# A change to a kernel

A Trainium2 kernel in Tile. Each change is traced through the code before it is run; then its result is given, and at the end why.

## The inputs

From the reference program:

~~~python
D_MODEL = 1024
BATCH = 1
SEQ = 256
DEPTH = 1
ATT_Q_HEADS = 8
ATT_KV_HEADS = 2
ATT_HEAD_DIM = 64
WINDOW = 128
ATT_BLOCK = 128
GLA_HEADS = 4
GLA_DK = 64
GLA_DV = 128
GLA_GATE_RANK = 16
GLA_GATE_NORMALIZER = 16.0
GLA_CHUNK = 64
N_EXPERTS = 32
TOP_K = 4
D_EXPERT = 1024
SWIGLU_LIMIT = 7.0
SWIGLU_ALPHA = 1.702
MOE_BLOCK = 128
NORM_EPS = 1e-6
ATT_WIDTH = ATT_Q_HEADS * ATT_HEAD_DIM
ATT_KV_WIDTH = ATT_KV_HEADS * ATT_HEAD_DIM
GLA_K_WIDTH = GLA_HEADS * GLA_DK
GLA_V_WIDTH = GLA_HEADS * GLA_DV
MIX_WIDTH = ATT_WIDTH + GLA_V_WIDTH
IN_SPLITS = (ATT_WIDTH, ATT_KV_WIDTH, ATT_KV_WIDTH, GLA_K_WIDTH, GLA_K_WIDTH, GLA_V_WIDTH, GLA_V_WIDTH, GLA_GATE_RANK)
IN_WIDTH = 2 * ATT_WIDTH + 2 * ATT_KV_WIDTH + 2 * GLA_K_WIDTH + 2 * GLA_V_WIDTH + GLA_GATE_RANK - ATT_WIDTH
D_FF = 2816
A_HEADS = 8
A_HEAD_DIM = 64
A_WIDTH = A_HEADS * A_HEAD_DIM
MOBA_BLOCK = 256
MOBA_TOPK = 3
Q_CHUNK = 64
G_GROUPS = 8
G_CHUNK = 128
G_WIDTH = 512
G_GROUP_DIM = G_WIDTH // G_GROUPS
def setup_inputs(seed=0):
    out = dict(first_inputs(seed))
    for name, value in second_inputs(seed + 1).items():
        if name != "x":
            out[name + "_2"] = value
    return out
def setup_inputs(seed=0):
    import zlib
    import numpy as np
    out = dict(_drawn_inputs(seed))
    spreads = {}
    factors = {'g_post_mix': 4.626,
     'g_post_ffn': 8.0,
     'g_gla_norm': 2.715,
     'sinks': 4.359,
     'b_router': 3.606,
     'b_mlp1': 7.807,
     'b_mlp2': 8.0,
     'ffn1_norm_2': 2.792,
     'mix_norm_2': 2.812,
     'gmlp_ln_g_2': 8.0,
     'gmlp_ln_b_2': 45.82,
     'gmlp_b_s_2': 3.798,
     'b_gate_2': 8.0,
     'ffn2_norm_2': 3.149}
    for name, (base, spread) in spreads.items():
        noise = np.random.default_rng([zlib.crc32(name.encode()), seed]).standard_normal(out[name].shape)
        drawn = base * np.exp(spread * noise) if base else spread * noise
        out[name] = __import__('jax').numpy.asarray(drawn.astype(out[name].dtype))
    for name, factor in factors.items():
        out[name] = (out[name] * factor).astype(out[name].dtype)
    return out
~~~

## The kernel

This version passes the check below. Parts that the changes do not touch are left out, as marked.

~~~python
from contextlib import ExitStack
import numpy as np
import concourse.bass as bass
import concourse.tile as tile
from concourse import mybir
from concourse.bass import ds
from concourse._compat import with_exitstack
F32 = mybir.dt.float32
F32R = mybir.dt.float32r
BF16 = mybir.dt.bfloat16
I32 = mybir.dt.int32
U32 = mybir.dt.uint32
AF = mybir.ActivationFunctionType
OP = mybir.AluOpType
# ... lines 15 to 17 left out
D = 1024
KD = D // 128
NE = 32
CAP = 64
# ... lines 22 to 27 left out
NA = 4
# ... lines 29 to 40 left out
def body(ctx: ExitStack, tc: tile.TileContext, I, out, dbg=None, n_experts=NE):
# ... lines 42 to 47 left out
    xpool = ctx.enter_context(tc.tile_pool(name="xres", bufs=1))
    ring = ctx.enter_context(tc.tile_pool(name="ring", bufs=1))
    rst = ctx.enter_context(ExitStack())
    mconst = rst.enter_context(tc.tile_pool(name="mconst", bufs=1))
    ringe = rst.enter_context(tc.tile_pool(name="ringe", bufs=1))
    b13 = mconst.tile([128, 2 * D], BF16, name="b13")
    oh3 = mconst.tile([128, NE], BF16, name="oh3")
# ... lines 55 to 61 left out
    FC = S4.enter_context(tc.tile_pool(name="first", bufs=1, side="right"))
    psA = ctx.enter_context(tc.tile_pool(name="psA", bufs=4, space=bass.MemoryType.PSUM))
    SW = ctx.enter_context(ExitStack())
    banks = {"w": SW.enter_context(tc.tile_pool(name="psW", bufs=4, space=bass.MemoryType.PSUM))}
    ctx.enter_context(tc.manual_schedule())
    def acc(name):
        return psA.tile([128, 512], F32, name=name, tag="acc")
    def wps(name):
        if len(banks) == 1:
            return banks["w"].tile([128, 512], F32, name=name, tag="w")
        tags = banks["tags"]
        tags.append(tags.pop(0))
        return banks["w"].tile([128, 512], F32, name=name, tag=tags[-1], bufs=1)
    chunks = []
    state = {"loaded": 0}
    slots = [(ring, f"chunk{i}", 10 ** 9) for i in range(NA)]
# ... lines 78 to 80 left out
    tiles = {}
# ... lines 82 to 131 left out
        for _ in range(n):
# ... lines 133 to 166 left out
    x_tok = xpool.tile([128, 2, D], F32, name="x_tok", tag="xa")
# ... lines 168 to 184 left out
        small.append((t, bass.AP(tensor=src.tensor, offset=src.offset, ap=[[0, 128], [1, n]])))
# ... lines 186 to 211 left out
    nc.gpsimd.affine_select(ident, ones, pat, OP.is_equal, 0.0, base=0, channel_multiplier=-1)
    nc.gpsimd.affine_select(upper, ones, pat, OP.is_ge, 0.0, base=0, channel_multiplier=-1)
# ... lines 214 to 253 left out
    def split(pool, src, shape, name, tag, bufs, hi_view=None):
# ... lines 255 to 259 left out
    def mm3(ps, wl, xl, nk, first=True, k0=0):
        (wh, wo), (xh, xo) = wl, xl
        for k in range(nk):
            for a, b in ((wh(k), xh[:, k0 + k, :]), (wh(k), xo[:, k0 + k, :]), (wo(k), xh[:, k0 + k, :])):
                nc.tensor.matmul(ps, a, b, start=first, stop=False, skip_group_check=True)
                first = False
# ... lines 266 to 271 left out
        for _ in range(3):
# ... lines 273 to 284 left out
        nc.scalar.activation(y, ss, AF.Sqrt, scale=scale, bias=eps_t[:, 0:1])
        nc.vector.tensor_scalar(v, ss, scale, EPS, op0=OP.mult, op1=OP.add)
# ... lines 287 to 295 left out
    class Rstd:
        def __init__(self, pool, ps, y=None):
            self.pool, self.ps, self.y = pool, ps, y
            self.p = self.part = None
        def add(self, c, square):
# ... lines 301 to 303 left out
            nc.tensor.matmul(self.p[32 * g:32 * g + 32, :T], avg, square, start=(c < 4), stop=(c >= 4),
                             tile_position=(0, 32 * g), skip_group_check=True)
# ... lines 306 to 330 left out
    def down3(banks, w, xh, xl, first):
        wh, wl = w
        for c in range(KD):
            o = banks[c // 2][:, (c % 2) * 256:(c % 2) * 256 + 256]
            cs = slice(c * 128, (c + 1) * 128)
# ... lines 336 to 343 left out
        def __init__(self, pool, bufs, ahead, high=0, tag=None):
# ... lines 345 to 404 left out
    class Normed:
# ... lines 406 to 410 left out
        def high(self, c0, c1, x=None):
            for c in range(c0, c1):
                nc.scalar.activation(self.hi[:, c, :], self.x[:, c, :] if x is None else x[:, c - c0, :], AF.Copy,
                                     scale=self.gain(c))
# ... lines 415 to 435 left out
    class Attention:
# ... lines 437 to 439 left out
        def step(self, i):
# ... lines 441 to 467 left out
            for h, b, sl in parts:
                nc.scalar.activation(S[:, h, sl], ps[h][:, sl], AF.Exp, bias=nm[:, b, h:h + 1],
                                     scale=0.125 if self.scale is None else self.scale[:, b:b + 1],
# ... lines 471 to 518 left out
    with ExitStack() as ph:
        P = ph.enter_context(tc.tile_pool(name="pre", bufs=1, side="right"))
# ... lines 521 to 536 left out
        ps = [wps("xp") for _ in range(4)]
# ... lines 538 to 616 left out
        Z = S0.enter_context(tc.tile_pool(name="att", bufs=1, side="right"))
# ... lines 618 to 713 left out
        def gla_scale():
# ... lines 715 to 720 left out
            for n in range(len(work) + 2):
# ... lines 722 to 724 left out
                if 1 <= n <= len(work):
                    _, _, a, b = work[n - 1]
                    nc.scalar.activation(ts[n - 1], a if b is None else ts[n - 1], AF.Exp)
                if n < len(work):
                    _, _, a, b = work[n]
                    ts.append(Z.tile([128, 8, 64], F32, name="gexp", tag="gexp", bufs=2))
# ... lines 731 to 771 left out
        def gla_out():
            o_sb = late["o"] = P.tile([128, 2, 4, 128], F32, name="o_sb", tag="qT")
            for b in range(2):
# ... lines 775 to 786 left out
                nc.scalar.activation(o_sb[:, b], po.rearrange("p (h v) -> p h v", h=4), AF.Copy)
                scr = Z.tile([128, 4, 128], F32, name="scr", tag="gexp", bufs=2)
                nc.scalar.activation(scr, po.rearrange("p (h v) -> p h v", h=4), AF.Square, scale=128.0 ** -0.5)
# ... lines 790 to 798 left out
        def gla_end(h):
# ... lines 800 to 803 left out
            of = Z.tile([128, T], F32, name="of", tag=("ks", "kd", "qs", "bT")[h])
            nc.vector.scalar_tensor_tensor(of, pt[:, :T], 0.5, sgT[:, h, :], op0=OP.mult, op1=OP.mult)
            nc.scalar.activation(mixh[:, 4 + h, :], of, AF.Copy)
            yield
            nc.vector.tensor_tensor(mixl[:, 4 + h, :], of, mixh[:, 4 + h, :].bitcast(F32), op=OP.subtract)
# ... lines 809 to 814 left out
        def gains():
            nc.vector.scalar_tensor_tensor(gs[:, 2, :], modT[:, 32:40], 1.0, vT[:, 16:24], op0=OP.add, op1=OP.mult)
            nc.vector.tensor_tensor(gs[:, 3, :], modT[:, 40:48], vT[:, 24:32], op=OP.mult)
            nc.vector.tensor_tensor(w_rt, w_rt, gs[:, 2, :][:, :, None].to_broadcast([128, KD, NE]), op=OP.mult)
# ... lines 819 to 838 left out
        def modulate_some(n):
            for _ in range(n):
# ... lines 841 to 844 left out
        for u in range(18):
# ... lines 846 to 850 left out
            if u < 4:
                nc.scalar.activation(qT[:, u, :], z, AF.Copy)
            elif u == 4:
                nc.scalar.activation(kT, z, AF.Copy)
            elif u == 5 or 10 <= u < 14:
                tmp = Y.tile([128, T], F32, name="vtmp", tag="vtmp", bufs=2)
                nc.scalar.activation(tmp, z, AF.Copy)
                pipe.start(later(to_tok(tmp, av if u == 5 else gv[:, :, (u - 10) * 128:(u - 9) * 128])))
            elif u < 8:
                nc.scalar.activation(gkT[:, u - 6, :], z, AF.Copy)
            elif u < 10:
                nc.scalar.activation(gqT[:, u - 8, :], z, AF.Copy, scale=0.125)
            else:
                i = u - 14
                nc.scalar.activation(sgT[:, i, :], z, AF.Tanh, scale=0.5)
# ... lines 866 to 869 left out
        S1.close()
        more_slots(rst, "ringb", NB, state["moe_end"])
        Y = rst.enter_context(tc.tile_pool(name="ringc", bufs=1))
# ... lines 873 to 877 left out
        y_ps = [acc("y") for _ in parts]
        def out_k(k, w, n):
            b, h = parts[n]
            t, cs = slice(b * 128, (b + 1) * 128), slice(h * 512, (h + 1) * 512)
            for i, (x, v) in enumerate(((mixh, w[0]), (mixl, w[0]), (mixh, w[1]))):
                nc.tensor.matmul(y_ps[n], x[:, k, t], v[:, cs], start=(k + i == 0), stop=(k + i == 9),
                                 skip_group_check=True)
        for k in range(6):
            if k == 4:
                pipe.drain()
                S0.close()
                more_slots(rst, "ringd", ND, state["moe_end"])
# ... lines 890 to 914 left out
        slots.extend((Y, f"ringc{i}", state["moe_end"]) for i in range(NC))
        load_more()
        for n, (b, h) in enumerate(parts):
            xv = x_tok[:, b, h * 512:(h + 1) * 512]
# ... lines 919 to 922 left out
    S4.close()
# ... lines 924 to 927 left out
    def plan_block():
        def reg(name):
            order[name] = len(U.items)
        def plan_ffn(n, seq):
            for f in range(NF):
                seq.append(("gu", f))
                if f == 2:
                    seq.append(("d", 0))
                if f > 1 and (n == 1 or f < NF - 2):
                    seq.append(("d", f - 1))
# ... lines 938 to 964 left out
    def swiglu(F, n, xn, seq, down, each=None, y=None):
        sp = {}
        gups = {}
        st = Stats(B, acc) if y is None else Rstd(B, acc, y)
        rs = None
        def act(f, halves=((0, 2),)):
            gu = F.tile([128, 2, T], F32, name="gu", tag="gu", bufs=2)
            s = F.tile([128, T], F32, name="fs", tag="fs", bufs=2)
            for a0, a1 in halves:
                p = gups[f][a0][:, a0 * T:a1 * T].rearrange("p (a t) -> p a t", t=T)
                nc.vector.tensor_tensor(gu[:, a0:a1, :], p,
                                        rs[:, None, :].to_broadcast([128, a1 - a0, T]), op=OP.mult)
# ... lines 977 to 984 left out
        for kind, f in seq:
            if kind == "gu":
# ... lines 987 to 1001 left out
                mm3(gups[f][1][:, T:2 * T], pair(U.get(order[("u", n, f)])), xn.pair, KD, first=last)
# ... lines 1003 to 1011 left out
    def ffn1(x, xn, x_out, gain, y):
        dps = []
        def down(f, sp):
            if not dps:
                dps.extend(acc("dn") for _ in range(4))
            down3(dps, U.get(order[("d", 1, f)]), *sp, f == 0)
        with tc.tile_pool(name="ffn1", bufs=1, side="right") as F:
            swiglu(F, 1, xn, seq1, down, y=y)
        out = Normed(B, x_out, gain)
        for b in range(5):
            if b < 4:
                cs = slice(2 * b, 2 * b + 2)
                nc.vector.scalar_tensor_tensor(x_out[:, cs, :], dps[b].rearrange("p (a t) -> p a t", a=2), 0.5,
                                               x[:, cs, :], op0=OP.mult, op1=OP.add)
# ... lines 1026 to 1029 left out
    with ExitStack() as ph:
        P = ph.enter_context(tc.tile_pool(name="moe", bufs=1, side="right"))
        more_slots(rst, "ringf", NF2, state["moe_end"])
        q1 = P.tile([128, 2, NE], F32, name="q1")
        gt2 = P.tile([128, 2, NE, 2], F32, name="gt2")
        for b in range(2):
            nc.gpsimd.tensor_copy(gt2[:, b, :, 0], tokid[:, b:b + 1].to_broadcast([128, NE]))
        nit = P.tile([128, NE], I32, name="nit")
        def select(qsl, n, w=CAP, tag="sel", bufs=2):
            sel = P.tile([128, 2, n, w], F32R, name="sel", tag=tag, bufs=bufs)
            for b in range(2):
                nc.vector.tensor_tensor(sel[:, b, 0:n, :], slot1[:, None, 0:w].to_broadcast([128, n, w]),
                                        qsl(b).to_broadcast([128, n, w]), op=OP.is_equal)
            return sel
        def gather_rows(sel, w):
            ps = []
            for q in range(2):
                p = wps("xrp")
                if q == 0:
                    for b in range(2):
                        nc.tensor.matmul(p[0:w, 0:1], sel[:, b].bitcast(F32), yt[:, b:b + 1], start=(b == 0),
                                         stop=(b == 1), skip_group_check=True)
                    yg = P.tile([128, 1], F32, name="yg", tag="yg", bufs=2)
                    nc.vector.tensor_copy(yg[0:w, :], p[0:w, 0:1])
# ... lines 1054 to 1072 stand in the diff
                for c in range(4):
                    k = 4 * q + c
                    at = p[:, c * w + i * CAP:c * w + (i + 1) * CAP]
                    if c < 2:
                        nc.scalar.activation(xg[:, k, :], at, AF.Identity, scale=gs[:, 2, k:k + 1],
                                             bias=modT[:, 24 + k:25 + k])
                    elif c == 2:
                        v = xg[:, k:k + 2, :]
                        at = p[:, c * w:4 * w].rearrange("p (c s) -> p c s", c=2)[:, :, i * CAP:(i + 1) * CAP]
                        nc.vector.tensor_tensor(v, at, gs[:, 2, k:k + 2][:, :, None].to_broadcast([128, 2, CAP]),
                                                op=OP.mult)
                        nc.vector.tensor_tensor(v, v, modT[:, 24 + k:26 + k][:, :, None].to_broadcast([128, 2, CAP]),
                                                op=OP.add)
        def gather_few(sel, w, xg):
# ... lines 1087 to 1092 left out
            for b in range(2):
                for x in (x_hi, x_lo):
                    for g in range(n):
                        nc.tensor.matmul(p[w * g:w * g + w, 0:m], ys[:, b], x[:, b, g * m:(g + 1) * m].bitcast(F32),
                                         start=(b == 0 and x is x_hi), stop=(b == 1 and x is x_lo),
                                         skip_group_check=True, tile_position=(0, w * g))
            xr = P.tile([128, 512], F32, name="xr", tag="yh", bufs=1)
            nc.scalar.activation(xr[:, 0:m], p[:, 0:m], AF.Copy)
# ... lines 1101 to 1103 left out
            for c in range(m):
                transpose(qs[c // h][:, c % h * 128:(c % h + 1) * 128], xr[:, c * 128:(c + 1) * 128])
            for c in range(m):
                at = qs[c // h][:, c % h * 128:(c % h + 1) * 128].rearrange("p (g s) -> p g s", g=n)
                if c < h:
                    to = xg.rearrange("p (g c) s -> p c g s", c=m)[:, c]
                    for v, t, op in ((at, gs[:, 2, :], OP.mult), (to, modT[:, 24:32], OP.add)):
                        t = t.rearrange("p (g c) -> p c g", c=m)[:, c, :, None].to_broadcast([128, n, w])
                        nc.vector.tensor_tensor(to, v, t, op=op)
                else:
                    for g in range(n):
                        k = m * g + c
                        nc.scalar.activation(xg[:, k, :], at[:, g], AF.Identity, scale=gs[:, 2, k:k + 1],
                                             bias=modT[:, 24 + k:25 + k])
        groups = [list(range(e, min(e + GB, n_experts))) for e in range(0, n_experts, GB)]
        def group_size(gi):
            return len(groups[gi])
        def group_select(gi):
            e0 = groups[gi][0]
            n = group_size(gi)
            return select(lambda b: q1[:, b, e0:e0 + n][:, :, None], n)
        def group_tile(gi):
            return [P.tile([128, KD, CAP], F32, name="xg", tag="xg", bufs=3) for _ in groups[gi]]
        strict = P.tile([128, 128], BF16, name="strict", tag="selx")
        nc.gpsimd.affine_select(strict, ones, pat, OP.is_gt, 0.0, base=0, channel_multiplier=-1)
        ones_b = P.tile([128, 128], BF16, name="ones_b", tag="sg")
# ... lines 1130 to 1135 stand in the diff
                for c in range(4 * h, 4 * h + 4):
                    transpose(pts[c // 2][:, (c % 2) * 256 + b * 128:(c % 2) * 256 + b * 128 + 128],
                              x_tok[:, b, c * 128:(c + 1) * 128])
            nc.scalar.activation(x1[:, 4 * h:4 * h + 2, :], pts[2 * h].rearrange("p (a t) -> p a t", a=2), AF.Copy)
            nc.vector.tensor_copy(x1[:, 4 * h + 2:4 * h + 4, :], pts[2 * h + 1].rearrange("p (a t) -> p a t", a=2))
            if h == 0:
                yt = token_rstd(P, 1)
        for c in range(KD):
            g = c % 4
            nc.tensor.matmul(pl[32 * g:32 * g + 32, :T], w_rt[:, c, :], x1[:, c, :], start=(c < 4), stop=(c >= 4),
                             tile_position=(0, 32 * g), skip_group_check=True)
        lpart = P.tile([128, T], F32, name="lpart", tag="og")
        nc.scalar.activation(lpart, pl[:, :T], AF.Copy)
        pl = wps("pl2")
        for b in range(2):
# ... lines 1151 to 1164 stand in the diff
                                           op0=OP.mult, op1=OP.add)
        v8 = P.tile([128, 2, 8], F32, name="v8")
        i8 = P.tile([128, 2, 8], U32, name="i8", tag="yh")
        if8 = P.tile([128, 2, 8], F32, name="if8", tag="yl")
        for b in range(2):
            nc.vector.max(v8[:, b, :], rt[:, b, :])
# ... lines 1171 to 1175 left out
        for b in range(2):
            nc.vector.tensor_tensor(oh[:, b], iota_e[:, None, :].to_broadcast([128, 4, NE]),
                                    if8[:, b, 0:4][:, :, None].to_broadcast([128, 4, NE]), op=OP.is_equal)
# ... lines 1179 to 1182 left out
        nc.tensor.matmul(pp[:, 0:32], strict, M[:, 0, :], start=True, stop=False, skip_group_check=True)
        nc.tensor.matmul(pp[:, 32:64], ones_b, M[:, 0, :], start=False, stop=False, skip_group_check=True)
        nc.tensor.matmul(pp[:, 32:64], strict, M[:, 1, :], start=False, stop=False, skip_group_check=True)
        nc.tensor.matmul(pp[:, 64:96], ones_b, M[:, 0, :], start=False, stop=False, skip_group_check=True)
        nc.tensor.matmul(pp[:, 64:96], ones_b, M[:, 1, :], start=False, stop=True, skip_group_check=True)
# ... lines 1188 to 1193 stand in the diff
        nmax = P.tile([128, 1], I32, name="nmax")
# ... lines 1195 to 1206 stand in the diff
        nc.scalar.activation(ex, ex, AF.Exp)
        og = P.tile([128, 2, 4, NE], F32, name="og", tag="og")
        nc.vector.tensor_reduce(es[:, 0, :], ex, axis=AX.X, op=OP.add)
        nc.vector.reciprocal(es[:, 1, :], es[:, 0, :])
        nc.vector.tensor_tensor(ex, ex, es[:, 1, :][:, :, None].to_broadcast([128, 2, 4]), op=OP.mult)
# ... lines 1212 to 1225 stand in the diff
            return o_ps[2 * b + h][:, c:c + m]
        def slots_of(e, sel, w, pm):
            for b in range(2):
                for c in range(128 // w):
                    nc.tensor.matmul(pm[w * c:w * c + w, 0:2], sel[:, b, :].bitcast(F32), gt2[:, b, e, :],
                                     start=(b == 0), stop=(b == 1), skip_group_check=True, tile_position=(0, w * c))
# ... lines 1232 to 1244 stand in the diff
                uv = u.rearrange("p (f s) -> p f s", s=2)
                g = P.tile([128, 256], F32, name="g", tag="g", bufs=1)
                s = P.tile([128, 256], F32, name="s", tag="s", bufs=1)
                a = a_sb[:, r, :]
                nc.vector.tensor_scalar(g, uv[:, :, 0], 7.0, None, op0=OP.min)
                nc.scalar.activation(s, g, AF.Sigmoid, scale=1.702)
                nc.vector.tensor_scalar(a, uv[:, :, 1], -7.0, 7.0, op0=OP.max, op1=OP.min)
                nc.vector.tensor_tensor(g, g, s, op=OP.mult)
                nc.vector.scalar_tensor_tensor(a, a, 1.0, g, op0=OP.add, op1=OP.mult)
        def turn(a_sb, rs, aT, pt):
            for r in rs:
                for h in range(2):
                    transpose(pt[:, (2 * r + h) * 128:(2 * r + h + 1) * 128], a_sb[:, r, h * 128:(h + 1) * 128])
                nc.scalar.activation(aT[:, r * 256:(r + 1) * 256], pt[:, r * 256:(r + 1) * 256], AF.Copy)
        def down_q(yp, w, wt, q, aT, part=None):
# ... lines 1260 to 1262 left out
            for h in range(2):
                a = aT[:, (2 * r + h) * 128 + c * w:(2 * r + h) * 128 + (c + 1) * w]
                for d in range(n):
# ... lines 1266 to 1270 left out
                    nc.tensor.matmul(yp[w * d:w * d + w, 0:m], a, wt[:, o:o + m],
                                     start=(q + h == 0), stop=(q + h == 4), skip_group_check=True,
                                     tile_position=(0, w * d))
        def rows_out(yp, w, tg):
            m = w * D // 128
            yh = P.tile([128, m], F32R, name="yh", tag="yh", bufs=1)
            yl = P.tile([128, m], F32R, name="yl", tag="yl", bufs=1)
            nc.scalar.activation(yh, yp[:, 0:m], AF.Copy, scale=tg[:, 1:2])
            nc.vector.scalar_tensor_tensor(yl, yp[:, 0:m], tg[:, 1:2], yh.bitcast(F32), op0=OP.mult, op1=OP.subtract)
            return yh, yl
        def between():
            for p in o_ps:
                nc.vector.tensor_copy(seen, p[:, 0:1])
        def spread(rows, w, sg):
            n = 128 // w
            for g in range(n // 2):
                if g:
                    between()
                for y in rows:
                    for b in range(2):
                        for dh in (g, g + n // 2):
                            p = slice(w * dh, w * dh + w)
                            nc.tensor.matmul(o_part(b, dh, n), sg[p, b * 128:(b + 1) * 128], y[p, :], start=False,
                                             stop=False, skip_group_check=True, tile_position=(w * dh, 0))
        seen = P.tile([128, 1], F32, name="seen")
        NX = (T - CAP) // MORE
# ... lines 1297 to 1306 left out
        def further(e, ax):
            def load(key, n):
                wt = P.tile([128, 512], F32, name="wx", tag="yl" if n % 2 else "aT", bufs=1)
# ... lines 1310 to 1317 left out
            us = [wps("v")]
            up_start(us, MORE, e)
            for k in range(KD):
                for u, i, c in blocks(us, MORE):
                    nc.tensor.matmul(u, xgx[:, k, :], load(("m1", e, k), i), start=False, stop=(k == KD - 1),
                                     skip_group_check=True, tile_position=(0, c))
            glu(us, ax)
# ... lines 1325 to 1338 left out
                            further(e, ax)
        ng = len(groups)
        ahead = late = None
        for e in range(n_experts):
            gi, j = divmod(e, GB)
            look = e == groups[gi][-1] and gi + 1 < ng
# ... lines 1345 to 1357 stand in the diff
            if late is not None:
                spread(*late)
            up(0, (3,))
            up(1, (3,))
            if e == n_experts - 1:
                gs3 = [P.tile([128, 512], F32, name="gs3", tag="xg", bufs=3) for _ in range(2)]
                for _ in gain_row(gs3, 3):
                    pass
            more = nc.values_load(nit[0:1, e:e + 1], min_val=0, max_val=NX)
            def up_more(ks, e=e):
                vs = [wps("v")]
                if 0 in ks:
                    up_start(vs, MORE, e)
                for k in ks:
                    for u, n, c in blocks(vs, MORE):
                        nc.tensor.matmul(u, xgx[:, k, :], raw(("m1", e, k))[:, n * 512:(n + 1) * 512], start=(k == 4),
                                         stop=(k % 4 == 3), skip_group_check=True, tile_position=(0, c))
                return vs[0]
            vx = P.tile([128, 512], F32, name="vx", tag="aT", bufs=1)
            with tc.If(more > 0):
                next_slots(e, q1, CAP)
                nc.scalar.activation(vx, up_more(range(4)), AF.Copy)
            for k in range(4):
# ... lines 1381 to 1387 stand in the diff
                for k in range(4, KD):
                    up(0, (k,))
                    up(1, (k,))
                x_tok = xpool.tile([128, 2, D], F32, name="x_tok", tag="xa")
                for b in range(2):
                    nc.gpsimd.tensor_tensor(x_tok[:, b, :], x_hi[:, b, :].bitcast(F32), x_lo[:, b, :].bitcast(F32),
                                            op=OP.add)
            else:
                up(0, (4, 5))
                if look:
                    gather_half(xrs, 0, w, nxg)
                up(0, (6, 7))
                if look:
                    gather_half(xrs, 1, w, nxg)
                up(1, range(4, KD))
            if e == min(BIAS_AT, n_experts - 1):
                gd = P.tile([128, 2, 4, NE], F32, name="gd", tag="g", bufs=1)
                gT = P.tile([128, T], F32, name="gT", tag="s", bufs=1)
                nc.vector.tensor_copy(gd, gt2[:, :, None, :, 1].to_broadcast([128, 2, 4, NE]))
# ... lines 1407 to 1409 left out
                nc.scalar.activation(gT, pt[:, :T], AF.Copy)
                dump("gT", gT[0:32, :])
                for g in range(2):
                    if g:
                        between()
                    for b in range(2):
                        for q in (g, g + 2):
                            r = slice(32 * q, 32 * q + 32)
                            nc.tensor.matmul(o_part(b, q, 4), gT[r, b * 128:(b + 1) * 128], b2[r, :], start=False,
                                             stop=False, skip_group_check=True, tile_position=(32 * q, 0))
# ... lines 1420 to 1426 stand in the diff
                glu([vx], ax)
            aT = P.tile([128, 512], F32, name="aT", tag="aT", bufs=1)
            for k in range(4, KD):
# ... lines 1430 to 1435 stand in the diff
            yp = wps("yp")
            down_q(yp, CAP, raw(("m2", e, 0)), 0, aT)
            turn(a_sb, (1,), aT, pt)
            for q in range(1, 4):
                down_q(yp, CAP, raw(("m2", e, q)), q, aT)
            tags, banks["tags"] = banks["tags"], ["u0", "u1"]
# ... lines 1442 to 1450 left out
            banks["tags"] = tags
            for q in range(4):
                done(("m2", e, q))
            late = rows_out(yp, CAP, tg), CAP, sg
            if e == groups[gi][-1]:
                cur = ahead
        MW.close()
        del banks["tags"]
        banks["w"] = ctx.enter_context(tc.tile_pool(name="psV", bufs=4, space=bass.MemoryType.PSUM))
        rst.close()
        B = ctx.enter_context(tc.tile_pool(name="blk2", bufs=1))
# ... lines 1462 to 1466 left out
        E = ph.enter_context(tc.tile_pool(name="moe_end", bufs=1, side="right"))
# ... lines 1468 to 1473 left out
        for b, h in parts:
            cs = slice(h * 512, (h + 1) * 512)
            squares(0, o_ps[2 * b + h], b, h)
            nc.vector.tensor_tensor(u[:, b, cs], o_ps[2 * b + h], gs3[h], op=OP.mult)
        r = token_rstd(E, 0)
        load_table(AF.Sigmoid)
        x2 = xpool.tile([128, KD, T], F32, name="x2", tag="xb")
        xn = Normed(B, x2, vcol("ffn1_norm_2"))
        for h in range(2):
            for b in range(2):
                xv = x_tok[:, b, h * 512:(h + 1) * 512]
                nc.vector.scalar_tensor_tensor(xv, u[:, b, h * 512:(h + 1) * 512], r[:, b:b + 1], xv, op0=OP.mult,
                                               op1=OP.add)
        pts = [acc("x2t").rearrange("p (a t) -> p a t", a=2) for _ in range(4)]
        for h in range(2):
            for b in range(2):
                for c in range(4 * h, 4 * h + 4):
                    transpose(pts[c // 2][:, c % 2, b * 128:(b + 1) * 128], x_tok[:, b, c * 128:(c + 1) * 128])
# ... lines 1492 to 1495 left out
        for b, h in parts:
            squares(1, x_tok[:, b, h * 512:(h + 1) * 512], b, h)
# ... lines 1498 to 1501 left out
        for q in range(4):
# ... lines 1503 to 1505 left out
            else:
                nc.scalar.activation(x, pts[q], AF.Copy)
        dump("x2T", x2)
    x3 = xpool.tile([128, KD, T], F32, name="x3", tag="xa")
# ... lines 1510 to 1512 left out
    with ExitStack() as mx:
        Q = mx.enter_context(tc.tile_pool(name="mix2", bufs=1, side="right"))
# ... lines 1515 to 1521 left out
        m2 = mx.enter_context(ExitStack())
        W = m2.enter_context(tc.tile_pool(name="mix2a", bufs=1, side="right"))
# ... lines 1524 to 1526 left out
        m3 = m2.enter_context(ExitStack())
        W3 = m3.enter_context(tc.tile_pool(name="mix2b", bufs=1, side="right"))
        lng = W3.tile([128, 512], F32, name="lng")
        lnb = W3.tile([128, 512], F32, name="lnb")
        for t, s in ((lng, I["gmlp_ln_g_2"]), (lnb, I["gmlp_ln_b_2"])):
            nc.gpsimd.dma_start(t, bass.AP(tensor=s.tensor, offset=s.offset, ap=[[0, 128], [1, 512]]))
# ... lines 1533 to 1538 left out
        def turned(src, dst, scale=None):
            for a in range(2):
                pt = acc("tt2")
# ... lines 1542 to 1545 left out
                if scale is None:
                    nc.scalar.activation(d, pt[:, :256].rearrange("p (b c) -> p b c", b=2), AF.Copy)
                else:
                    for b in range(2):
                        nc.scalar.activation(d[:, b, :], pt[:, b * 128:(b + 1) * 128], AF.Copy, scale=scale[:, b:b + 1])
        def gelu2(ps, rs, dst, j):
            z = W3.tile([128, 2, T], F32, name="z", tag="z", bufs=2)
            t = W3.tile([128, 2, T], F32, name="ge", tag="ge", bufs=2)
            nc.vector.tensor_tensor(z, ps, rs[:, None, :].to_broadcast([128, 2, T]), op=OP.mult)
# ... lines 1555 to 1557 left out
            nc.scalar.activation(t, t, AF.Tanh, scale=0.7978845608028654 * 0.044715)
# ... lines 1559 to 1564 left out
        def values2(ps, dst):
            d = W3.tile([128, 2, T], F32, name="vt2", tag="vt2", bufs=1)
            nc.scalar.activation(d, ps, AF.Copy)
            yield
            yield from turned(d, dst, st.r.y)
        def spatial_weights(ws, wT):
            for q in range(2):
                pt = acc("wst")
                for g in range(4):
                    transpose(pt[:, g * 128:(g + 1) * 128], ws[:, q * 4 + g, :])
                nc.scalar.activation(wT[:, q * 4:q * 4 + 4, :], pt.rearrange("p (g i) -> p g i", g=4), AF.Copy)
                yield
            nc.gpsimd.affine_select(wT, wT, [[0, 8], [1, 128]], OP.is_ge, 0.0, base=0, channel_multiplier=-1)
        def layer_norm():
# ... lines 1579 to 1587 left out
            for b in range(2):
                yield
                nc.vector.tensor_scalar(vg[:, b, :], vg[:, b, :], mv[:, b, 0:1], rsd[:, b:b + 1], op0=OP.subtract,
# ... lines 1591 to 1594 left out
        def spatial(i):
            pm = acc("mx")
            for s in range(2):
                nc.tensor.matmul(pm[64 * s:64 * s + 64, :T], ident[0:32, 2 * i + s:2 * i + s + 1].to_broadcast([32, 64]),
                                 bs[:, None, :].to_broadcast([32, 2, 128]), start=True, stop=False,
# ... lines 1600 to 1608 left out
            nc.scalar.activation(gmh[:, i, :], t, AF.Copy)
            yield
            nc.vector.tensor_tensor(gml[:, i, :], t, gmh[:, i, :].bitcast(F32), op=OP.subtract)
        st = Stats(B, acc)
        rs = None
        held = []
        for n, j in enumerate(IN2):
            ps = wps("z2")
            for a in range(2):
                mm3(ps[:, a * T:(a + 1) * T], pair(U.get(order[("in2", j, a)])), xn.pair, KD, first=(a == 0))
# ... lines 1619 to 1632 left out
            held.append((j, ps.rearrange("p (a t) -> p a t", a=2)))
            while rs is not None and held:
                k, z = held.pop(0)
                i = 2 * (k % 2)
                if k < 2:
                    nc.scalar.activation(q2[:, i:i + 2, :], z, AF.Copy)
                elif k < 4:
                    nc.vector.tensor_tensor(k2[:, i:i + 2, :], z, rs[:, None, :].to_broadcast([128, 2, T]), op=OP.mult)
# ... lines 1641 to 1648 left out
        A = Attention(W3, acc, q2, lambda i: k2[:, i, :], lambda i, s, b: v2[:, b, 128 * i + 64 * s:128 * i + 64 * s + 64],
                      mask2_b, y8, None, ath, atl)
        for j in range(8):
            ps = wps("gt")
            for a in range(2):
                mm3(ps[:, a * T:(a + 1) * T], pair(U.get(order[("gate", j, a)])), xn.pair, KD, first=(a == 0))
# ... lines 1655 to 1661 left out
            nc.vector.tensor_tensor(g, ps.rearrange("p (a t) -> p a t", a=2), rs[:, None, :].to_broadcast([128, 2, T]),
                                    op=OP.mult)
            for a in range(2):
                nc.scalar.activation(g[:, a, :], g[:, a, :], AF.Tanh, scale=0.5, bias=hb[:, 2 * j + a:2 * j + a + 1])
# ... lines 1666 to 1668 left out
        m3.close()
        m2.close()
        W = mx.enter_context(tc.tile_pool(name="mix2d", bufs=1, side="right"))
        mgh = W.tile([128, KD, T], F32R, name="mgh")
        mgl = W.tile([128, KD, T], F32R, name="mgl")
        def merged(c, ps):
# ... lines 1675 to 1678 left out
            nc.scalar.activation(mgh[:, c, :], g[:, 0, :], AF.Copy)
            yield
            nc.vector.tensor_tensor(mgl[:, c, :], g[:, 0, :], mgh[:, c, :].bitcast(F32), op=OP.subtract)
        for j in range(2):
            for a in range(2):
                ua, ug = (U.get(order[(s, j, a)]) for s in ("ba", "bg"))
                for o in range(2):
                    ps = wps("br")
                    mm3(ps[:, 0:T], pair(ua, 256, o * 128), (ath, atl), 4)
                    mm3(ps[:, T:2 * T], pair(ug, 256, o * 128), (gmh, gml), 4, first=False)
# ... lines 1689 to 1691 left out
        x4 = xpool.tile([128, KD, T], F32, name="x4", tag="xb")
# ... lines 1693 to 1704 left out
    x5 = xpool.tile([128, 2, D], F32, name="x5", tag="xa")
    parts = ((0, 0), (0, 1), (1, 0), (1, 1))
    dps, fg, held = [], [], []
    def part(n):
        b, h = parts[n]
        return b, h, slice(h * 512, (h + 1) * 512)
    def turn_x4(f):
        if f == 0:
            t = B.tile([128, D], F32, name="fgain", tag="sq", bufs=1)
            g = I["final_norm_2"]
            nc.gpsimd.dma_start(t, bass.AP(tensor=g.tensor, offset=g.offset, ap=[[0, 128], [1, D]]))
            fg.append(t)
        elif f < 5:
            b, h, cs = part(f - 1)
# ... lines 1719 to 1721 left out
            nc.scalar.activation(x5[:, b, cs], pt, AF.Copy)
        elif f == NF - 1:
            load_table(AF.Sqrt)
    def down_part(n, f, w, sp):
        b, h, cs = part(n)
# ... lines 1727 to 1739 left out
    F = ctx.enter_context(tc.tile_pool(name="ffn2", bufs=1, side="right"))
    swiglu(F, 2, xn, seq2, down2, turn_x4)
    o_tok = F.tile([128, 2, D], F32, name="o_tok")
    def sums(n):
        b, h, cs = part(n)
# ... lines 1745 to 1748 left out
    def gained(n):
        b, _, cs = part(n)
# ... lines 1751 to 1755 left out
    def scaled(n, r):
        b, h, cs = part(n)
# ... lines 1758 to 1798 left out
~~~

## The check

Each version is built for the chip and then run in the instruction-level simulator with its race detector on. The run must end, and the outputs must be finite and agree with the reference within bounds. A version can fail by a data race, a semaphore race, a deadlock, NaN or inf, wrong values, a read of memory that it has not written, or a refusal by the build. The simulator fills memory that was never written with NaN and refuses most reads of bytes that still belong to an earlier tile. Tile gives a tile its slot at its first write; tiles of one tag take their slots in the order in which the code first writes them, while other ready work may be reordered; a deadlock over slots is found when the kernel is built.

## Change 1, to the kernel above

~~~diff
--- before.py
+++ after.py
@@ -1054,19 +1054,22 @@
                     ps.append(yg)
                     first = p
                 else:
-                    for n, pn in ((1, p), (0, first)):
-                        for b in range(2):
-                            for x in (x_hi, x_lo):
+                    for n, pn in ((0, p), (1, first)):
+                        for x in (x_hi, x_lo):
+                            for b in range(2):
                                 nc.tensor.matmul(pn[0:w, :], sel[:, b], x[:, b, n * 512:(n + 1) * 512],
                                                  start=(b == 0 and x is x_hi), stop=(b == 1 and x is x_lo),
                                                  skip_group_check=True)
                     ps += [p, first]
             return ps
+        def gather_out(ps, w):
+            xr = []
+            for q in range(2):
+                xr.append(P.tile([128, 512], F32, name="xr", tag="yl" if q else "yh", bufs=1))
+                nc.scalar.activation(xr[q][0:w, :], ps[1 + q][0:w, :], AF.Copy, scale=ps[0][0:w, :])
+            return ps[1:], xr
         def gather_half(ps, q, w, xgs):
-            yg, p = ps[0], ps[1 + q]
-            q = 1 - q
-            xr = P.tile([128, 512], F32, name="xr", tag="yh", bufs=1)
-            nc.scalar.activation(xr[0:w, :], p[0:w, :], AF.Copy, scale=yg[0:w, :])
+            p, xr = ps[0][q], ps[1][q]
             for c in range(4):
                 nc.tensor.transpose(p[:, c * w:(c + 1) * w], xr[0:w, c * 128:(c + 1) * 128], ident[0:w, 0:w])
             for i, xg in enumerate(xgs):
@@ -1130,6 +1133,10 @@
         nc.gpsimd.memset(ones_b, 1.0)
         x1 = xpool.tile([128, KD, T], F32, name="x1", tag="xb")
         pts = [acc("ht") for _ in range(4)]
+        SW.close()
+        MW = ph.enter_context(ExitStack())
+        banks["w"] = MW.enter_context(tc.tile_pool(name="psM", bufs=1, space=bass.MemoryType.PSUM))
+        banks["tags"] = ["w0", "w1"]
         pl = wps("pl")
         for h in range(2):
             for b in range(2):
@@ -1151,14 +1158,27 @@
             nc.tensor.matmul(pl[:, b * 32:(b + 1) * 32], lpart[:, b * 128:(b + 1) * 128], fold, start=(b == 0),
                              stop=(b == 1), skip_group_check=True)
         dump("x1T", x1)
+        o_ps = [acc("moe_o") for _ in range(4)]
+        for p in o_ps:
+            nc.tensor.matmul(p, oh3[96:128, 0:1].to_broadcast([32, 128]), b13[96:128, 0:512], start=True, stop=False,
+                             skip_group_check=True, tile_position=(96, 0))
+        def blocks(us, w):
+            n = 128 // w
+            return [(us[i // n][w * (i % n):w * (i % n) + w, :], i, w * (i % n)) for i in range(4)]
+        def up_start(us, w, e):
+            for u, i, c in blocks(us, w):
+                nc.tensor.matmul(u, oh3[:, e:e + 1].to_broadcast([128, w]), b13[:, i * 512:(i + 1) * 512], start=True,
+                                 stop=False, skip_group_check=True, tile_position=(0, c))
+        def up_banks():
+            return [banks["w"].tile([128, 512], F32, name=f"u{i}", tag=f"u{i}") for i in range(2)]
+        us0 = up_banks()
+        up_start(us0, CAP, 0)
         x_hi = xpool.tile([128, 2, D], F32R, name="x_hi", tag="xb")
         x_lo = P.tile([128, 2, D], F32R, name="x_lo")
-        for h in (1, 0):
+        for h in range(2):
             for b in range(2):
                 cs = slice(h * 512, (h + 1) * 512)
                 nc.scalar.activation(x_hi[:, b, cs], x_tok[:, b, cs], AF.Copy)
-                nc.gpsimd.tensor_tensor(x_lo[:, b, cs], x_tok[:, b, cs], x_hi[:, b, cs].bitcast(F32), op=OP.subtract)
-        slots.append((xpool, "xa", state["moe_end"] - 14))
         rt = P.tile([128, 2, NE], F32, name="rt", tag="aT")
         for b in range(2):
             nc.vector.scalar_tensor_tensor(rt[:, b, :], pl[:, b * 32:(b + 1) * 32], yt[:, b:b + 1], lbias,
@@ -1188,6 +1208,17 @@
         nc.vector.scalar_tensor_tensor(q1, pp[:, 0:64].rearrange("p (b e) -> p b e", b=2), 1.0, M,
                                        op0=OP.add, op1=OP.mult)
         sel0 = group_select(0)
+        for h in range(2):
+            for b in range(2):
+                cs = slice(h * 512, (h + 1) * 512)
+                nc.vector.tensor_tensor(x_lo[:, b, cs], x_tok[:, b, cs], x_hi[:, b, cs].bitcast(F32), op=OP.subtract)
+        slots.append((xpool, "xa", state["moe_end"] - 14))
+        xg0 = group_tile(0)
+        w = group_size(0) * CAP
+        xrs = gather_out(gather_rows(sel0, w), w)
+        for h in range(2):
+            gather_half(xrs, h, w, xg0)
+        cur = sel0, xg0
         nc.vector.tensor_scalar(nit, pp[:, 64:96], float(MORE - 1 - CAP), None, op0=OP.add)
         nc.vector.tensor_scalar(nit, nit, MORE.bit_length() - 1, None, op0=OP.arith_shift_right)
         nc.vector.tensor_scalar(nit, nit, 0.0, None, op0=OP.max)
@@ -1195,12 +1226,6 @@
         nc.vector.tensor_reduce(nmax, nit, axis=AX.X, op=OP.max)
         q3 = P.tile([128, 2, NE], F32, name="q3")
         nc.vector.tensor_scalar(q3, q1, -float(CAP), None, op0=OP.add)
-        xg0 = group_tile(0)
-        w = group_size(0) * CAP
-        xrs = gather_rows(sel0, w)
-        for h in range(2):
-            gather_half(xrs, h, w, xg0)
-        cur = sel0, xg0
         ex = P.tile([128, 2, 4], F32, name="ex")
         es = P.tile([128, 2, 2], F32, name="esum")
         nc.vector.tensor_tensor(ex, v8[:, :, 0:4], v8[:, :, 0:1].to_broadcast([128, 2, 4]), op=OP.subtract)
@@ -1212,14 +1237,6 @@
         for b in range(2):
             nc.vector.tensor_tensor(og[:, b], oh[:, b], ex[:, b, :][:, :, None].to_broadcast([128, 4, NE]), op=OP.mult)
             nc.vector.tensor_reduce(gt2[:, b, :, 1], og[:, b].rearrange("p k e -> p e k"), axis=AX.X, op=OP.add)
-        SW.close()
-        MW = ph.enter_context(ExitStack())
-        banks["w"] = MW.enter_context(tc.tile_pool(name="psM", bufs=1, space=bass.MemoryType.PSUM))
-        banks["tags"] = ["w0", "w1"]
-        o_ps = [acc("moe_o") for _ in range(4)]
-        for p in o_ps:
-            nc.tensor.matmul(p, oh3[96:128, 0:1].to_broadcast([32, 128]), b13[96:128, 0:512], start=True, stop=False,
-                             skip_group_check=True, tile_position=(96, 0))
         def o_part(b, dh, n):
             m = D // n
             h, c = divmod(dh * m, 512)
@@ -1232,13 +1249,6 @@
         def slot_rows(pm, tg, sg):
             nc.vector.tensor_copy(tg, pm[:, 0:2])
             nc.vector.tensor_scalar(sg, iota_t, pm[:, 0:1], None, op0=OP.is_equal)
-        def blocks(us, w):
-            n = 128 // w
-            return [(us[i // n][w * (i % n):w * (i % n) + w, :], i, w * (i % n)) for i in range(4)]
-        def up_start(us, w, e):
-            for u, i, c in blocks(us, w):
-                nc.tensor.matmul(u, oh3[:, e:e + 1].to_broadcast([128, w]), b13[:, i * 512:(i + 1) * 512], start=True,
-                                 stop=False, skip_group_check=True, tile_position=(0, c))
         def glu(us, a_sb, rs=(0,)):
             for r in rs:
                 u = us[r]
@@ -1345,13 +1355,14 @@
             sel, xg = cur
             if look:
                 nsel = group_select(gi + 1)
-            us = [banks["w"].tile([128, 512], F32, name=f"u{i}", tag=f"u{i}") for i in range(2)]
+            us = up_banks() if e else us0
             def up(i, ks, us=us, xg=xg, e=e, j=j):
                 for k in ks:
                     for u, n, c in blocks(us, CAP)[2 * i:2 * i + 2]:
                         nc.tensor.matmul(u, xg[j][:, k, :], raw(("m1", e, k))[:, n * 512:(n + 1) * 512],
                                          start=False, stop=(k == KD - 1), skip_group_check=True, tile_position=(0, c))
-            up_start(us, CAP, e)
+            if e:
+                up_start(us, CAP, e)
             for k in range(3):
                 up(0, (k,))
                 up(1, (k,))
@@ -1381,7 +1392,7 @@
                 done(("m1", e, k))
             if look:
                 w = group_size(gi + 1) * CAP
-                xrs = gather_rows(nsel, w)
+                xrs = gather_out(gather_rows(nsel, w), w)
                 nxg = group_tile(gi + 1)
                 ahead = nsel, nxg
             if e == n_experts - 1:
@@ -1420,7 +1431,7 @@
             a_sb = P.tile([128, 2, 256], F32, name="a_sb", tag="yl", bufs=1)
             tg = P.tile([128, 2], F32, name="tg", tag="tg", bufs=1)
             sg = P.tile([128, T], F32R, name="sg", tag="sg", bufs=1)
-            glu(us, a_sb, (0, 1))
+            glu(us, a_sb)
             ax = P.tile([128, 1, 256], F32, name="ax", tag="sely", bufs=1)
             with tc.If(more > 0):
                 nc.vector.tensor_tensor(vx, vx, up_more(range(4, KD)), op=OP.add)
@@ -1430,6 +1441,7 @@
                 done(("m1", e, k))
             pt = wps("apt")
             turn(a_sb, (0,), aT, pt)
+            glu(us, a_sb, (1,))
             pm = banks["w"].tile([128, 512], F32, name="pm", tag="u0")
             slots_of(e, sel[:, :, j], CAP, pm)
             slot_rows(pm, tg, sg)
~~~

### Trace

1. The diff, hunk by hunk.
- `gather_rows`: the row halves and the hi/lo order change. It touches `p`, `first`, `x_hi`, `x_lo`.
- `gather_out` is new: two `xr` tiles, tags "yh" and "yl". `gather_half` takes them and loses its swap.
- `SW.close()` and the `psM` pool move above `pl`; `wps` now has tags w0, w1 from there.
- `o_ps` (four `acc` banks), `blocks`, `up_start`, `up_banks` and `us0` (u0, u1) move up to just after `pl2` is filled.
- `x_lo` moves from GpSimd to Vector, after `sel0`; the `xa` slot append follows it.
- The first group's gather moves above the `nit` computation.
- In the loop: `us0` serves e = 0, `gather_out` wraps `gather_rows`, and `glu` is split into (0,) and (1,).

2. Do the halves still match? Formerly `ps` was [yg, half 1, half 0] with `q = 1 - q`. Now n = 0 goes to the second `p` and n = 1 to `first`, and `ps += [p, first]` gives [yg, half 0, half 1]. `gather_out` returns `ps[1:]`, so `ps[0][q]` is half q, and k = 4q + c picks the matching gain. The start flag falls on (b = 0, x_hi) and the stop on (b = 1, x_lo), each first and last in the new order. The indices agree.

3. Does the start on `first` harm `yg`? `yg` is copied out by `nc.vector.tensor_copy(yg[0:w, :], p[0:w, 0:1])` before the matmuls with n = 1 overwrite that bank. This is a tracked write after read, so the value survives.

4. Tags "yh" and "yl" in the prologue: `i8` and `if8` hold them, with their last printed use in the `oh` comparison, ahead of `pp`. In the loop, `spread(*late)` reads the former `yh`/`yl` rows before k = 3, ahead of `gather_out`. `a_sb` (tag "yl") is first written by `glu`, after `gather_half(xrs, 1, w, nxg)`. Each `xr` is 512 × 4 = 2048 bytes, as is `a_sb` at 2 × 256 × 4. The slots are passed on in order and do not grow.

5. Is `x_lo` on Vector legal, and early enough? Its operands are all in SBUF and its output stays F32R. The first reader is `gather_rows(sel0, w)`, placed after it. The ring gets the `xa` slot only after the last `x_lo` line, so `x_tok` is not offered away early by that append. `x_hi` takes "xb" from `x1`, whose matmuls into `pl` come earlier. This move holds.

6. `us0`: `up_start(us0, CAP, 0)` starts u0 and u1 in column positions 0 and 64, covering quadrants 0-1 and 2-3. The PSUM page of the Trainium skill says that a start clears bits per bank and per written quadrant, so the two do not clear one another. For e = 0 the loop then accumulates with `start=False`, and `if e:` prevents a second start. The bias is added once. Both banks stay live from here until `glu` reads them in the loop.

7. `glu(us, a_sb)` defaults to `rs=(0,)`; `glu(us, a_sb, (1,))` comes before `pm` takes tag u0 and before `turn(a_sb, (1,), aT, pt)`. `a_sb[:, 1]` is written before it is read. `g` and `s` have one slot each, and every product is consumed inside its own `glu` trip.

8. PSUM banks at the early pool. `psA` has 4 and `psM` has w0, w1, u0, u1 with one slot each, 8 banks in total. `pts` uses the four `acc` slots and is emptied by the two copies per h. `o_ps` then takes all four, written by the b13 matmuls and accumulated into by `spread` up to the end. `pl` takes w0. If no left-out line calls `wps`, `pl2` takes w1. Both are read before `pp` is filled: `lpart` reads `pl`, and `rt` reads `pl2`. Up to that point each tile finds a free slot.

9. Who holds `pp`? Its creation is in the left-out lines 1179 to 1182, unchanged. At its first write the banks stand thus: four are `o_ps`, two are `us0`, and w0 and w1 remain. `wps` would place it in one of those two; `acc` would make it wait for `o_ps`, whose last reads are after the expert loop.

10. Does `pp` end before the first gather? The new order is: `q1` reads `pp[:, 0:64]`; `sel0`; `x_lo`; `gather_rows(sel0, w)`; `gather_out`; two `gather_half`; then `nc.vector.tensor_scalar(nit, pp[:, 64:96], ...)`. Formerly that `nit` read preceded the gather, and psW had four rotating slots. Now `pp` is still owed a read while the gather runs.

11. The gather by hand, taking `pp` in w0. q = 0: `wps("xrp")` rotates to w1; `yt` matmuls write it and `yg` is copied. q = 1: `wps("xrp")` rotates to w0, and its first write is the n = 0 matmul into `p`. That write needs w0, which is released only after every accessor of `pp`, the `nit` read included. If `pp` sits in w1 instead, the q = 0 tile meets the same obstacle. Two successive `wps` calls on two tags cover both, so the unseen number of earlier calls does not matter.

12. Can the `nit` read go ahead by itself? It is a Vector instruction, placed after the `nc.vector.tensor_tensor(v, at, ...)` lines of both `gather_half` calls. Those read transposes in `p`, which need `xr`, which needs the gather matmuls, which need the slot of `pp`. In code order the cycle closes: the `xrp` first write waits for `pp`'s release, the release waits for `nit`, and `nit` stands behind Vector work that waits for `xrp`. A freely reordering scheduler could lift `nit`, since it needs only `pp`. The body, however, enters `tc.manual_schedule()`, which points to the written order being kept. Its exact rule is not printed, and this is the main doubt.

13. Later trips: in the loop, `gather_rows(nsel, w)` uses both w tags. The `up_more(range(4))` tile is read at once into `vx`, and no other w tile is owed a read when the gather begins. For the last e, `look` is false and no gather happens. The middle trips are not affected by the fault.

14. Weighing. Values, halves, start flags, the "yh"/"yl" handover and the split `glu` hold as traced. Between the moved `o_ps`, `us0` and the two `xrp` tiles all eight banks are claimed, while `pp` still awaits the `nit` read: nine live tiles for eight banks. With the written order kept, the slot request can never be met, and the builder should report this before any simulation. The forecast is a deadlock over the slot of `pp`; the remaining chance is that the scheduler moves the `nit` read ahead.

Verdict before the run: it deadlocks (chance of passing: 9 in 100).

### Result

The version deadlocked.

~~~text
DeadlockException: Deadlock detected!
Tile xrp_1870 (needed by I-1871, InstMatmult from kernel.py::1060) is waiting for a slot of tag 'w0' of pool 'psM' (bufs=1); all of that tag's slots are held by pp_1849.
If the tiles on a line above must be live at the same time, raise bufs= for their tag or give some of them another tag.
  line 1807, in kernel: with tile.TileContext(nc) as tc:
~~~

## Trying a fix

Step 11 found it: xrp_1870, the second tile of gather_rows, needs tag 'w0', still held by pp_1849 because the nit read of pp[:, 64:96] stands behind both gather_half calls. That read can precede the gather again; placing it before sel0 leaves the moved gather intact.

~~~diff
--- before.py
+++ after.py
@@ -1208,4 +1208,5 @@
         nc.vector.scalar_tensor_tensor(q1, pp[:, 0:64].rearrange("p (b e) -> p b e", b=2), 1.0, M,
                                        op0=OP.add, op1=OP.mult)
+        nc.vector.tensor_scalar(nit, pp[:, 64:96], float(MORE - 1 - CAP), None, op0=OP.add)
         sel0 = group_select(0)
         for h in range(2):
@@ -1220,5 +1221,4 @@
             gather_half(xrs, h, w, xg0)
         cur = sel0, xg0
-        nc.vector.tensor_scalar(nit, pp[:, 64:96], float(MORE - 1 - CAP), None, op0=OP.add)
         nc.vector.tensor_scalar(nit, nit, MORE.bit_length() - 1, None, op0=OP.arith_shift_right)
         nc.vector.tensor_scalar(nit, nit, 0.0, None, op0=OP.max)
~~~

Both printed reads of pp now precede the gather, so its w0 slot can be released before xrp_1870 is first written. No tile or byte is added: nit already has its own tile, and its remaining integer steps still follow in order. The remaining risk is a later fault hidden by the build stopping here, such as another slot wait in the expert loop around us0 or the split glu. Chance of passing: 85 in 100.

The patched version passed the check.

The run confirms that the early `nit` read frees the slot of `pp` in time and that the check finds no further fault behind it; the patched version was not run on a chip. The patch cures the fault and keeps the moved gather. It gives up only the place of one Vector instruction, which now precedes `sel0`. Any place after the last matmul into `pp` and before `gather_rows(sel0, w)` should serve as well.

## Why change 1 failed

A tile in a tag with one slot keeps that slot until its last accessor is done, so under a kept order no read of it may stand, on its engine, behind work that waits for the tag's next first write. Tile's slot rule, with the written order kept under `tc.manual_schedule()`, decides the case. Before the change `psW` gave four slots and the `nit` read preceded the gather; the change took away both protections.

On a chip. The build stops while the instructions are being ordered, so no program exists and nothing reaches a chip.

The trace in hindsight. The forecast of change 1 was right, and by the reported cause. Steps 10 to 12 decided it, step 11 by its first case, with `pp` in `w0`. The count of nine tiles for eight banks in step 14 holds: four `o_ps`, two `us0`, `pp` and two `xrp`.

Step 4 is false in one detail: "`i8` and `if8` hold them, with their last printed use in the `oh` comparison". Only `if8` is read there; no printed line uses `i8` after its creation. Step 11 errs in its second case: "If `pp` sits in w1 instead, the q = 0 tile meets the same obstacle". `wps` alternates, and no printed line calls it between `pp` and the gather, so with `pp` in `w1` the q = 0 tile would take `w0` and the q = 1 tile would again be the one that blocks.

Steps 8 and 9 rested on left-out lines for where the w tiles lie; the message settles the place of `pp`. Step 12 left open how `tc.manual_schedule()` treats the `nit` read; the deadlock shows that it was not moved ahead, and the patched version passes with the read written ahead.

To carry over. When a change moves work under a smaller PSUM pool with one slot per tag, list every tile of the rotating tags that is still owed a read, and check that its last read stands before the tag comes round again, above all under `tc.manual_schedule()`.
